# A change to a kernel

A Trainium2 kernel in raw Bass for eight cores. Each change is traced through the code before it is run; then its result is given, and at the end why.

## The inputs

From the reference program:

~~~python
D_MODEL = 1024
BATCH = 16
SEQ = 2048
DEPTH = 1
N_MEM = 256
D_CONV = D_MODEL
CONV_WIDTH = 3
FOX_HEAD_DIM = 128
FOX_HEADS = D_MODEL // FOX_HEAD_DIM
FOX_WIDTH = FOX_HEADS * FOX_HEAD_DIM
XA_HEADS = 4
XA_HEAD_DIM = D_MODEL // XA_HEADS
XA_WIDTH = XA_HEADS * XA_HEAD_DIM
D_FF = -(-8 * D_MODEL // (3 * 256)) * 256
Q_BLOCK = 128
EPS = 1e-6
IN_SPLITS = (D_CONV, D_CONV, D_CONV, FOX_WIDTH, FOX_WIDTH, FOX_WIDTH, XA_WIDTH,
             D_MODEL, D_MODEL, D_MODEL, FOX_HEADS)
IN_COLS = sum(IN_SPLITS)
def setup_inputs(seed: int = 0) -> dict:
    key = jax.random.key(seed)
    ks = jax.random.split(key, 24)
    f32 = jnp.float32
    nrm = lambda k, shape, fan: jax.random.normal(k, shape, f32) * fan ** -0.5
    gain = lambda k, shape: 1.0 + 0.02 * jax.random.normal(k, shape, f32)
    L = DEPTH
    return {
        "x": jax.random.normal(ks[0], (BATCH, SEQ, D_MODEL), f32),
        "mem": jax.random.normal(ks[1], (BATCH, N_MEM, D_MODEL), f32),
        "norm1_g": gain(ks[2], (L, D_MODEL)),
        "w_in": nrm(ks[3], (L, D_MODEL, IN_COLS), D_MODEL),
        "conv_w": nrm(ks[4], (L, CONV_WIDTH, D_CONV), CONV_WIDTH),
        "conv_b": 0.02 * jax.random.normal(ks[5], (L, D_CONV), f32),
        "fox_f_bias": 2.0 + 2.0 * jax.random.uniform(ks[6], (L, FOX_HEADS), f32),
        "fox_q_g": gain(ks[7], (L, FOX_HEAD_DIM)),
        "fox_k_g": gain(ks[8], (L, FOX_HEAD_DIM)),
        "mem_norm_g": gain(ks[9], (L, D_MODEL)),
        "w_mem_kv": nrm(ks[10], (L, D_MODEL, 2 * XA_WIDTH), D_MODEL),
        "xa_q_g": gain(ks[11], (L, XA_HEAD_DIM)),
        "xa_k_g": gain(ks[12], (L, XA_HEAD_DIM)),
        "w_br_conv": nrm(ks[13], (L, D_CONV, D_MODEL), D_CONV),
        "w_br_fox": nrm(ks[14], (L, FOX_WIDTH, D_MODEL), FOX_WIDTH),
        "w_br_xa": nrm(ks[15], (L, XA_WIDTH, D_MODEL), XA_WIDTH),
        "w_o": nrm(ks[16], (L, D_MODEL, D_MODEL), D_MODEL),
        "norm2_g": gain(ks[17], (L, D_MODEL)),
        "w_ffn_in": nrm(ks[18], (L, D_MODEL, 2 * D_FF), D_MODEL),
        "w_ffn_out": nrm(ks[19], (L, D_FF, D_MODEL), D_FF),
    }
~~~

## The kernel

This version passes the check below. Parts that the changes do not touch are left out, as marked.

~~~python
import math
from contextlib import ExitStack
import numpy as np
import concourse.bass as bass
import concourse.mybir as mybir
from concourse.bass_utils import run_bass_kernel_spmd
F32 = mybir.dt.float32
BF16 = mybir.dt.bfloat16
AF = mybir.ActivationFunctionType
ALU = mybir.AluOpType
N_CORES = 8
D = 1024
S = 2048
NB = 2
NT = S // 128
KC = D // 128
NMEM = 256
DFF = 2816
NF = DFF // 128
IN_COLS = 10248
OFF_CB, OFF_CC, OFF_CV, OFF_FQ, OFF_FK, OFF_FV, OFF_XQ, OFF_GA, OFF_GB, OFF_GC, OFF_FF = (
    0, 1024, 2048, 3072, 4096, 5120, 6144, 7168, 8192, 9216, 10240)
EPS = 1e-6
NEG = -30000.0
V_STEP = 130
V_END = 8 * NT * V_STEP
BOUNDARY_SHARE = 3.0
SCALE_FOX = 1.0 / math.sqrt(128.0)
SCALE_XA = 1.0 / 16.0
GATE_OFF = {"fox": OFF_GB, "conv": OFF_GA, "xa": OFF_GC}
FOX_BLOCKS = [(qb, j) for qb in range(4) for j in range(4 * qb + 4)]
class Engine:
    def __init__(self, e):
        self.e = e
        self.passed = {}
    def wait_ge(self, sem, value):
        if self.passed.get(id(sem), 0) < value:
            self.passed[id(sem)] = value
            self.e.wait_ge(sem, value)
def weave(main, side, every):
    out = []
    side = list(side)
    n = 0
    for chunk in main:
        out.append(chunk)
        n += 1
        if side and n % every == 0:
            out.append(side.pop(0))
    return out + side
def norm_front(i):
    return [("nsq", i), ("nln", i), ("nrs", i), ("xn", i)]
def turned_by_dma(i):
    which, b, t = i
    return which == "1" and b > 0 or which == "2" and t >= 8
def norm_back(i):
    return [("dtr", i)] if turned_by_dma(i) else [("tr", i), ("tre", i)]
def order_norm1(b):
    out = []
    for t in range(NT):
        loads_ = range(3) if t == 0 else range(t + 2, min(t + 3, NT))
        out.append([("xload", ("1", b, n)) for n in loads_] + norm_front(("1", b, t))
                   + (norm_back(("1", b, t - 1)) if t else []))
    out.append(norm_back(("1", b, NT - 1)))
    return out
def order_v(b):
    out = []
    for t in range(NT):
        out.append(([("vones", b)] if t == 0 else []) + [("mm", ("v", b, t, 0)), ("vev0", (b, t)), ("mm", ("v", b, t, 1)), ("vev1", (b, t)),
                    ("wf", (b, t))])
    return out
def order_first_head(b):
    units = [(which, T) for T in range(4) for which in (0, 1)]
    decay = {1: [("lfadd", b), ("lfexp", b), ("lfln", b)], 3: [("dz", b), ("dzev", b)],
             4: [("dc", b), ("dcev", b)], 5: [("de", b), ("deev", b), ("bias", b)]}
    out = []
    for u in range(len(units) + 1):
        chunk = []
        if u < len(units):
            k = ("kq", b, 0) + units[u]
            chunk += [("mm", k), ("sq", k)] + ([("kqn", k)] if units[u][0] == 0 else [])
        if u > 0:
            k = ("kq", b, 0) + units[u - 1]
            chunk += [("ss", k), ("rln", k), ("rs", k)] + ([("kqn", k)] if units[u - 1][0] == 1 else [])
        out.append(chunk + decay.get(u, []))
    return out
def fox_filler(b, h):
    out = []
    due = {}
    def add(key, behind):
        out.append([("part", key)])
        out.append([("mm", key)])
        for late, what in behind:
            due.setdefault(len(out) - 1 + late, []).extend(what)
    def unit(which, T):
        k = ("kq", b, h + 1, which, T)
        if which == 0:
            add(k, [(0, [("sq", k), ("kqn", k)]), (2, [("ss", k), ("rln", k), ("rs", k)])])
        else:
            add(k, [(0, [("sq", k)]), (2, [("ss", k), ("rln", k)]), (3, [("rs", k), ("kqn", k)])])
    for T in range(4):
        k = (b, h, T)
        if h < 7:
            unit(0, T)
        add(("cc",) + k, [(0, [("ccev", k)])])
        taps = [("tap2", k)], [("tap1", k)], [("tap0", k)]
        if h < 7:
            behind = [(1, taps[0]), (2, taps[1]), (3, taps[2])]
        else:
            behind = [(1, taps[0] + taps[1]), (2, taps[2])]
        add(("cv",) + k, [(0, [("uhead", k), ("umul", k)])] + behind)
        if h < 7:
            unit(1, T)
        add(("cb",) + k, [(0, [("yconv", k)])])
    for n in sorted(due):
        if n < len(out):
            out[n] = [s for s in due[n] if s[0] == "ss"] + out[n] + [s for s in due[n] if s[0] != "ss"]
        else:
            out.append(due[n])
    return out
def order_fox(b):
    seq = [(h, i) for h in range(8) for i in range(len(FOX_BLOCKS))]
    out = [[("qk", (b, 0, 0)), ("exp", (b, 0, 0)), ("qk", (b, 0, 1)), ("exp", (b, 0, 1))]]
    late = []
    for h in range(8):
        filler = fox_filler(b, h)
        share = [BOUNDARY_SHARE if j == 4 * qb + 3 else 1.0 for qb, j in FOX_BLOCKS]
        total, so_far, given = sum(share), 0.0, 0
        for i, (qb, j) in enumerate(FOX_BLOCKS):
            chunk = [("pv", (b, h, i))] + (late.pop(0) if late else [])
            if j == 4 * qb + 3:
                k = (b, h, qb)
                chunk += [("orec", k), ("onorm", k + (0,)), ("onorm", k + (1,))]
                late = [[("ytr", k), ("yfox", k)]]
            n = h * len(FOX_BLOCKS) + i + 2
            if n < len(seq):
                chunk += [("qk", (b,) + seq[n]), ("exp", (b,) + seq[n])]
            so_far += share[i]
            upto = round(len(filler) * so_far / total)
            for piece in filler[given:upto]:
                chunk += piece
            given = upto
            out.append(chunk)
    return out + late
def order_merge(b, name):
    out = []
    for f in range(KC):
        for T in range(4):
            k = (name, b, f, T)
            chunk = [("mm", ("gate",) + k), ("gsig", k), ("mm", ("proj",) + k), ("gmul", k)]
            if name != "fox":
                chunk.append(("madd", k))
            out.append(chunk)
    return out
def order_mem(b):
    i = [("m", b, t) for t in range(2)]
    out = [norm_front(i[0]), norm_front(i[1]), norm_back(i[0]), norm_back(i[1])]
    for hx in range(4):
        k = [("mk", b, hx, c) for c in range(2)]
        out.append([("mm", k[0]), ("sq", k[0]), ("mm", k[1]), ("sq", k[1])])
        out.append([("ss", ("mk", b, hx)), ("rln", ("mk", b, hx)), ("rs", ("mk", b, hx)),
                    ("kqn", k[0]), ("kqn", k[1])])
    for half in range(2):
        for mt in range(2):
            out.append([("mm", ("mv", b, half, mt)), ("mvev", (b, half, mt))])
    return out
def xq_products(b, hx, T):
    return [step for c in range(2) for step in (("mm", ("xq", b, hx, c, T)), ("sq", ("xq", b, hx, c, T)))]
def xq_norm(b, hx, T):
    k = ("xq", b, hx, T)
    return [("ss", k), ("rln", k), ("rs", k)] + [("kqn", ("xq", b, hx, c, T)) for c in range(2)]
def order_xa(b):
    seq = [(hx, T) for hx in range(4) for T in range(4)]
    out = []
    for n in range(1, len(seq) + 2):
        chunk = []
        if n < len(seq):
            chunk += xq_products(b, *seq[n])
        if 0 <= n - 1 < len(seq):
            for mc in range(2):
                k = (b,) + seq[n - 1] + (mc,)
                chunk += [("xqk", k), ("xexp", k)]
        if n >= 2:
            k = (b,) + seq[n - 2]
            chunk += [("xl", k), ("xlln", k), ("xlrec", k)]
            for c in range(2):
                chunk += [("xpv", k + (c,)), ("yxa", k + (c,))]
        if n < len(seq):
            chunk += xq_norm(b, *seq[n])
        out.append(chunk)
    return out
def order_wo(b):
    def mms(t):
        return [("mm", ("wo", b, t, 0)), ("mm", ("wo", b, t, 1))]
    def sums(t):
        i = ("2", b, t)
        return [("woadd", (b, t, 0)), ("woadd", (b, t, 1)), ("x1st", (b, t)), ("nsq", i), ("nln", i), ("nrs", i)]
    out = [mms(0) + mms(1) + sums(0)]
    for t in range(NT):
        chunk = []
        if t + 2 < NT:
            chunk += mms(t + 2)
        if t + 1 < NT:
            chunk += sums(t + 1)
        chunk.append(("xn", ("2", b, t)))
        if t + 5 < NT:
            chunk.append(("xload", ("2", b, t + 5)))
        if t:
            chunk += norm_back(("2", b, t - 1))
        out.append(chunk)
    out.append(norm_back(("2", b, NT - 1)))
    return out
def order_ffn_in(b, hb):
    out = []
    for f in range(NF):
        for T2 in range(2):
            k = (b, hb, f, T2)
            out.append([("mm", ("fg",) + k), ("silu", k), ("mm", ("fu",) + k), ("fmul", k)])
    return out
def order_ffn_out(b, hb):
    tiles = [(half, tl) for half in range(2) for tl in range(8)]
    out = [[("yload", (b, hb) + tiles[n]) for n in range(3)]]
    for n, tile in enumerate(tiles):
        k = (b, hb) + tile
        out.append(([("yload", (b, hb) + tiles[n + 3])] if n + 3 < len(tiles) else [])
                   + [("mm", ("fo",) + k), ("foadd", k), ("ost", k)])
    return out
def order_all():
    chunks = []
    for b in range(NB):
        if b == 0:
            n1 = order_norm1(0)
            v = order_v(0)
            chunks += n1[:3] + v[:1] + [[("cols", 0), ("colsev", 0)]] + weave(n1[3:], v[1:], 1)
        else:
            chunks += order_v(b)
        chunks += order_first_head(b) + order_fox(b)
        merge = order_merge(b, "fox")
        chunks += merge[:28] + [[("xload", ("m", b, 0)), ("xload", ("m", b, 1))]] + merge[28:]
        merge = order_merge(b, "conv")
        chunks += weave(merge[:28], order_mem(b), 1) + weave(merge[28:], [xq_products(b, 0, 0), xq_norm(b, 0, 0)], 1)
        xa, merge = order_xa(b), order_merge(b, "xa")
        chunks += xa[:-2] + merge[:1] + xa[-2:-1] + merge[1:2] + xa[-1:]
        chunks += [[("xload", ("2", b, t)) for t in range(5)]] + merge[2:]
        wo = order_wo(b)
        chunks += wo[:10] + weave(order_ffn_in(b, 0), wo[10:], 5)
        rest = order_ffn_out(b, 0) + order_ffn_in(b, 1) + order_ffn_out(b, 1)
        chunks += weave(rest, order_norm1(b + 1), 4) if b + 1 < NB else rest
    return [step for chunk in chunks for step in chunk]
def build_program():
    nc = bass.Bass("TRN2", target_bir_lowering=False)
    def din(name, shape):
        return nc.dram_tensor(name, shape, F32, kind="ExternalInput").ap()
    x_d = din("x", [NB * S, D])
    mem_d = din("mem", [NB * NMEM, D])
# ... lines 255 to 275 left out
    out_d = nc.dram_tensor("out", [NB * S, D], F32, kind="ExternalOutput").ap()
# ... lines 277 to 282 left out
    def stationary_chunks(kind, b, rest, p, src, c0):
        return {(kind, b) + rest + (p,): (8, src[:, c0 + p * 256:c0 + (p + 1) * 256])}
# ... lines 285 to 306 left out
    def chunks_of(k):
# ... lines 308 to 313 left out
        if what == "kq":
            _, b, h, which, T = k
            return [("kq"[which], b, h // 2)]
        if what in ("xq", "mk"):
            return [k[:3]]
# ... lines 319 to 330 left out
    def cast_key(c):
        if c[0] in ("fg", "fu"):
            return (c[0], c[3])
        return (c[0],) + c[3:] if c[0] == "fo" else None
    loads = sorted(opens, key=lambda c: (opens[c], chunks_of(steps[opens[c]][1]).index(c)))
    casts = []
    for c in loads:
        if cast_key(c) and cast_key(c) not in casts:
            casts.append(cast_key(c))
    cast_of = {cast_key(c): c for c in reversed(loads) if cast_key(c)}
    scratch = {key: nc.dram_tensor("w_" + "_".join(str(x) for x in key), [128, 2048], BF16, kind="Internal").ap()
               for key in casts}
    W_PLACES = [("B", i) for i in range(6)], [("U", i) for i in range(4)], [("Z", i) for i in range(5)]
    w_place, w_value, w_free = {}, {}, {}
    w_count, held = {}, {}
    for c in loads:
        what, b = c[0], c[1]
        if c == ("k", b, 0) and b:
            for place_ in W_PLACES[1]:
                held[place_] = (steps.index(("mm", ("fu", b - 1, 1, NF - 1, 1))), None)
# ... lines 351 to 353 left out
        allowed = (W_PLACES[1] if what in ("k", "q") else W_PLACES[0] + W_PLACES[2]
                   if what in ("fg", "fu", "fo") or what == "v" and b else W_PLACES[0])
        p = min(allowed, key=lambda x: held.get(x, (-1, None))[0])
        w_free[c] = held.get(p)
        assert w_free[c] is None or w_free[c][0] < opens[c]
        w_place[c] = p
        held[p] = (closes[c], c)
        w_count[p] = w_count.get(p, 0) + 16
        w_value[c] = w_count[p]
    place, before = {}, {}
    users = {}
    def take(step, ring, at, freed_by):
        place[step] = at
        before[step] = users.get((ring, at))
        users[(ring, at)] = freed_by
    turn = {}
    def next_of(name, of):
        turn[name] = turn.get(name, -1) + 1
        return of[turn[name] % len(of)]
    TR = 7
# ... lines 374 to 379 left out
    G_RING = ("G", (5, 6, 7))
    mm_ring = {"kq": G_RING, "cc": G_RING, "cv": G_RING, "cb": G_RING, "mk": ("mk", (4, 5)), "mv": ("mk", (4, 5)),
               "wo": ("wo", (3, 4, 5, 6)), "fg": ("F", (0, 1, 2)), "fu": ("F", (0, 1, 2))}
    XA_RING = ("X", (4, 5, 6, 7))
    begun = set()
    for step in steps:
# ... lines 386 to 393 left out
        elif kind == "tr":
            take(step, "bank", TR, ("tre", k))
        elif kind == "wf" and k[1] == 0:
            take(step, "bank", 4, ("lfadd", k[0]))
        elif kind in ("dz", "dc", "de"):
# ... lines 399 to 407 left out
        elif kind == "xl":
            take(step, "bank", next_of(*XA_RING), ("xlln", k))
        elif kind == "pv" and FOX_BLOCKS[k[2]][1] == 0:
            qb = FOX_BLOCKS[k[2]][0]
            take(step, "bank", 3, ("onorm", (k[0], k[1], qb, 0)))
# ... lines 413 to 429 left out
        elif kind == "rln":
            end = k if k[0] == "kq" else k[:3] + (1,) + k[3:]
            if k[0] != "kq" or k[3] == 1:
                take(step, "tmp", next_of("tmp01", (0, 1)), ("kqn", end))
        elif kind == "xlln":
# ... lines 435 to 476 left out
    with ExitStack() as es:
        def sb(name, shape, dt):
            return es.enter_context(nc.sbuf_tensor(name, shape, dt))
        def ps(name, shape, dt):
            return es.enter_context(nc.psum_tensor(name, shape, dt))
        def semaphore(name):
            return es.enter_context(nc.semaphore(name))
        sem = {kind: semaphore("s_" + kind) for kind in per_kind if kind not in ("part", "xload", "yload", "x1st", "ost", "dtr")}
        s_dtr = [semaphore(f"dtr{i}") for i in range(2)]
        s_w = {p: semaphore(f"dw{p[0]}{p[1]}") for ps_ in W_PLACES for p in ps_}
        s_x = [semaphore(f"dx{i}") for i in range(5)]
        s_y = [semaphore(f"dy{i}") for i in range(4)]
        s_gt, s_wf = semaphore("dgt"), semaphore("dwf")
        s_cast = [semaphore("dcast0"), semaphore("dcast1")]
        s_consta, s_constb = semaphore("dconstA"), semaphore("dconstB")
        s_rawcols = semaphore("s_rawcols")
        s_ones, s_ident = semaphore("s_ones"), semaphore("s_ident")
        def at(kind, what):
            return sem[kind], nth[(kind, what)]
        def transposed(i):
            if turned_by_dma(i):
                s, value = dtr_value[i]
                return s_dtr[s], value
            return at("tre", i)
        regions = [sb("R0", [128, 16384], BF16), sb("R1", [128, 16384], BF16)]
        fm = [r[:].rearrange("p (a b) -> p a b", a=KC) for r in regions]
        VYC = sb("VYC", [128, V_END + 16384], BF16)
# ... lines 504 to 507 left out
        W = sb("W", [128, 6 * 2048], BF16)
# ... lines 509 to 542 left out
        def H(b):
            return fm[b % 2]
        def G(b):
            return fm[(b + 1) % 2]
        def V_tile(h, j):
            c0 = (h * NT + j) * V_STEP
            return VYC[:, c0:c0 + 129]
        def o_block(q):
            return bank[3 + q // 2][:, (q % 2) * 129:(q % 2 + 1) * 129]
        def o_pair(half):
            return bank[3 + half][:, 0:258].rearrange("p (a b) -> p a b", b=129)
        def yfox_tile(h):
            c0 = (h - 1) * NT * V_STEP
            return Q0[:] if h == 0 else VYC[:, c0:c0 + 2048]
        def yq_tile(k):
            t = tmps[place[("orec", k)]]
            return t[:, 0:256].bitcast(BF16), t[:, 256:260]
        def chunk_tile(c):
            where, i = w_place[c]
            if where == "B":
                flat = W[:, i * 2048:(i + 1) * 2048]
            elif where == "U":
                flat = regions[(c[1] + 1) % 2][:, 8192 + i * 2048:8192 + (i + 1) * 2048]
            else:
                flat = VYC[:, 22528 + i * 2048:22528 + (i + 1) * 2048]
            return flat.rearrange("p (a b) -> p a b", a=4 if c[0] in ("v", "wo", "mv", "fo") else 8)
        def col(i):
            return cols[:, i:i + 1]
        def kq_tile(b, which, h):
            s = 2 * (h % 2) + which
            return regions[(b + 1) % 2][:, s * 2048:(s + 1) * 2048]
        def key_scales(h, T):
            return key_scale[:, (h % 2) * NT + T * 4:(h % 2) * NT + T * 4 + 4]
        def xq_tile(hx):
            c0 = 8192 + (hx % 2) * 4096
            return VYC[:, c0:c0 + 4096].rearrange("p (a b) -> p a b", a=2)
        def tcols(T):
            return slice(T * 512, (T + 1) * 512)
        def norm_dst(i):
            which, b, t = i
            return (memT_v if which == "m" else H(b))[:, :, t * 128:(t + 1) * 128]
        def rms_tile(step):
            return tmps[place[step]]
        def slot_of_norm(i):
            return sts[place[("nsq", i)]]
        def tmp_of(kind, k):
            return tmps[place[(kind, k)]]
# ... lines 590 to 594 left out
        def sync_program(e):
# ... lines 596 to 598 left out
            for step in steps:
                kind, k = step
                if kind == "xload":
                    which, b, t = k
                    if gain_no[(which, b)] > n_gain:
                        if n_gain:
                            e.wait_ge(*at("xn", final_xn[n_gain]))
# ... lines 606 to 608 left out
                    free = before[step]
                    if free and free[0] == "xn":
                        e.wait_ge(*at(*free))
                    if value > 16:
                        e.wait_ge(s_x[s], value - 16)
                    src = (mem_d[b * NMEM + t * 128:b * NMEM + (t + 1) * 128, :] if which == "m"
                           else x_d[b * S + t * 128:b * S + (t + 1) * 128, :])
                    if free and free[0] == "x1st":
                        e.wait_ge(*at("xn", ("2",) + free[1]))
                    if s >= 3:
# ... lines 619 to 626 left out
                elif kind == "dtr":
                    which, b, t = k
                    e.wait_ge(*at("xn", k))
                    if which == "1":
                        e.wait_ge(*at("mm", ("wo", b - 1, NT - 1, 1)))
                    else:
# ... lines 633 to 663 left out
        def pool_program(e):
            e = Engine(e)
            def cast(keys, s):
                for key in keys:
                    kcn, src = chunks[cast_of[key]]
                    dst = scratch[key][:, 0:kcn * 2048 // (4 if key[0] in ("v", "wo", "mv", "fo") else 8)]
                    nc.gpsimd.dma_start(out=dst.rearrange("p (a b) -> p a b", a=kcn),
                                        in_=src.rearrange("(kc p) n -> p kc n", p=128)).then_inc(s, 16)
# ... lines 672 to 674 left out
            for c in loads:
# ... lines 676 to 687 left out
                if c == ("v", 0, 1, 1):
                    src = w_in[:, OFF_FF:OFF_FF + 8].rearrange("(kc p) n -> p kc n", p=128)
                    nc.gpsimd.dma_start(out=wf_sb[:], in_=src).then_inc(s_wf, 16)
                if c[0] in ("k", "q", "cc", "cv", "cb") and c[1] == 0 and c[2]:
                    cast(ffn_left[:4], s_cast[0])
                    ffn_left = ffn_left[4:]
                if c[0] in ("gate", "proj") and c[1] == 0:
                    cast(others_left[:4], s_cast[1])
                    others_left = others_left[4:]
# ... lines 697 to 699 left out
        N_CONSTB = 16 * 11
        def tensor_program(e):
            e = Engine(e)
            def group(out, pairs, s):
                n = len(pairs)
                for i, (l, r) in enumerate(pairs):
                    m = nc.tensor.matmul(out, lhsT=l, rhs=r, start=(i == 0), stop=(i == n - 1))
                m.then_inc(s, 1)
            def operands(k):
# ... lines 709 to 732 left out
                if what == "kq":
                    _, b, f, which, T = k
                elif what == "xq":
                    _, b, hx, f, T = k
# ... lines 737 to 748 left out
            for step in steps:
                kind, k = step
                free = before.get(step)
                if kind in ("ss", "tr", "wf", "dz", "dc", "de", "cols", "qk", "xqk", "xpv", "xl", "pv", "ytr") and free:
                    e.wait_ge(*at(*free))
                if kind in ("part", "mm"):
# ... lines 755 to 790 left out
                elif kind == "ss":
# ... lines 792 to 798 left out
                    for tile in tiles:
                        e.wait_ge(*at(*tile))
                    if k[0] == "kq" and k[3] == 0:
                        for i in range(4):
                            m = nc.tensor.matmul(bank[place[step]][:, i:i + 1],
# ... lines 804 to 853 left out
                elif kind == "pv":
                    b, h, i = k
                    qb, j = FOX_BLOCKS[i]
                    p = pbs[place[("exp", k)]]
                    if j == 0 and before[("pv2", k)]:
                        e.wait_ge(*at(*before[("pv2", k)]))
                    e.wait_ge(*at("exp", k))
                    e.wait_ge(*at("vones", b))
                    e.wait_ge(*at("vev1", (b, j)))
                    for q in range(max(j - 4 * qb, 0), 4):
                        m = nc.tensor.matmul(o_block(q), lhsT=p[:, q * 128:(q + 1) * 128], rhs=V_tile(h, j),
                                             start=(j == 0 and q % 2 == 0), stop=(j == 4 * qb + q),
                                             skip_group_check=True)
                    m.then_inc(sem["pv"], 1)
# ... lines 868 to 893 left out
        def scalar_program(e):
# ... lines 895 to 906 left out
            for step in steps:
# ... lines 908 to 931 left out
                elif kind == "tre":
                    which, b, t = k
                    e.wait_ge(*at("tr", k))
                    if which == "2":
                        e.wait_ge(*at("mm", ("gate", "xa", b, 7, 3)))
                    elif which == "m":
                        e.wait_ge(*at("mm", ("proj", "fox", b, 7, 3)))
                    act(out=norm_dst(k), in_=bank_tr[:], func=AF.Copy).then_inc(sem["tre"], 1)
# ... lines 940 to 965 left out
                elif kind == "rln":
                    n = NMEM if k[0] == "mk" else 512
                    e.wait_ge(*at("ss", k))
                    if free:
                        e.wait_ge(*at(*free))
                    if k[0] == "kq" and k[3] == 0:
                        _, b, h, _, T = k
                        if h >= 2 or b:
                            e.wait_ge(*at("exp", (b, h - 2, 39) if h >= 2 else (b - 1, h + 6, 39)))
                        act(out=key_scales(h, T), in_=bank[place[("ss", k)]][:, 0:4], func=AF.Ln, scale=1.0 / 128,
# ... lines 976 to 979 left out
                elif kind == "rs":
                    n = NMEM if k[0] == "mk" else 512
                    e.wait_ge(*at("rln", k))
                    if k[0] == "kq" and k[3] == 0:
                        t = key_scales(k[2], k[4])
                        act(out=t, in_=t, func=AF.Exp, scale=-0.5).then_inc(sem["rs"], 1)
# ... lines 986 to 1039 left out
        def vector_program(e):
# ... lines 1041 to 1045 left out
            for step in steps:
                kind, k = step
                free = before.get(step)
                if kind == "xn":
                    which, b, t = k
                    s, value = xt_value[("xload", k)]
                    e.wait_ge(s_gt, 16 * gain_no[(which, b)])
                    e.wait_ge(*at("nrs", k))
                    if free:
                        e.wait_ge(*(transposed(free[1]) if free[0] == "dtr" else at(*free)))
                    if which == "2":
                        e.wait_ge(*at("woadd", (b, t, 1)))
                    else:
# ... lines 1059 to 1112 left out
                elif kind == "kqn":
                    what = k[0]
                    e.wait_ge(*at("colsev", 0))
                    if what == "kq":
                        _, b, h, which, T = k
                        r = ("rln", k)
                        dst, g, n = kq_tile(b, which, h)[:, tcols(T)], col(38), 512
                        if h >= 2:
                            e.wait_ge(*at("qk", (b, h - 2, 39)))
# ... lines 1122 to 1128 left out
                    else:
# ... lines 1130 to 1134 left out
                        else:
                            e.wait_ge(*at("mm", ("proj", "fox", b, 7, 3)))
                    if what == "kq" and which == 0:
                        e.wait_ge(*at("mm", k))
                        e.wait_ge(*at("sq", k))
# ... lines 1140 to 1161 left out
                elif kind == "yfox":
                    b, h, qb = k
                    e.wait_ge(*at("ytr", k))
                    if h == 0 and b:
                        for s in range(4):
                            e.wait_ge(s_y[s], ost_value[(b - 1, s)])
# ... lines 1168 to 1265 left out
            def _(e):
                sync_program(e)
            @block.scalar
            def _(e):
                scalar_program(e)
            @block.vector
            def _(e):
                vector_program(e)
            @block.tensor
            def _(e):
                tensor_program(e)
            @block.gpsimd
            def _(e):
                pool_program(e)
    return nc
_NC_CACHE = {}
def _consts():
    ident = np.eye(128, dtype=np.float32)
    s = np.arange(128)
    utri = (s[:, None] <= s[None, :]).astype(np.float32)
    j = s // 8
    h = s % 8
    same_h = h[:, None] == h[None, :]
    mjj = (same_h & (j[:, None] < j[None, :])).astype(np.float32)
    mjji = (same_h & (j[:, None] <= j[None, :])).astype(np.float32)
    mneg = np.where(s[:, None] > s[None, :], NEG, 0.0).astype(np.float32)
    return {"c_ident": ident, "c_utri": utri, "c_mjj": mjj, "c_mjji": mjji, "c_mneg": mneg}
# ... lines 1293 to 1330 left out
~~~

## The check

Each version is built for the chip and then run in the instruction-level simulator with its race detector on. The run must end, and the outputs must be finite and agree with the reference within bounds. A version can fail by a data race, a semaphore race, a deadlock, NaN or inf, wrong values, a read of memory that it has not written, or a refusal by the build. The simulator fills memory that was never written with NaN and refuses most reads of bytes that still belong to an earlier tile.

## Change 1, to the kernel above

~~~diff
--- before.py
+++ after.py
@@ -51,7 +51,7 @@
     return [("nsq", i), ("nln", i), ("nrs", i), ("xn", i)]
 def turned_by_dma(i):
     which, b, t = i
-    return which == "1" and b > 0 or which == "2" and t >= 8
+    return which == "1" and b > 0 or which == "2" and t >= 4
 def norm_back(i):
     return [("dtr", i)] if turned_by_dma(i) else [("tr", i), ("tre", i)]
 def order_norm1(b):
~~~

### Trace

1. The diff has one hunk: `which == "2" and t >= 8` becomes `t >= 4`. Tiles `("2", b, 4..7)`, four per batch and eight in all, move from a PE transpose into bank `TR = 7` with a ScalarE copy (`tr`, `tre`) to a `dtr` DMA issued in `sync_program`. The source is the normalised `xn` tile; the destination is H(b), columns 512 to 1023. The counts of `tr`, `tre` and `s_dtr` change. No shape, space or new buffer changes.

2. Step order. `norm_back` gives `[("dtr", i)]`. `order_wo` chunk t=0 has no back step; t=1 gives tr/tre of tile 0; t=4 gives tr/tre of tile 3; t=5 now gives dtr of tile 4; t=8 gives dtr of tile 7. The last chunk gives dtr of tile 15. `wo[:10]` holds the first chunk and t=0 to 8, so dtr 4 to 7 all precede `order_ffn_in(b, 0)` in `steps`.

3. Can sync block in a circle? In chunk t=5 the steps relevant here are x1st 6, xn 5, xload 10 and dtr 4. The dtr waits `at("xn", k)` for tile 4, and xn 4 lies one chunk earlier. xload 10, behind an x1st user, waits xn of that earlier tile (`("2",) + free[1]`), with five loads issued before the phase: slot user tile 5, xn 5. A wait of xn 5 on a reused source slot would name an older tile's back step, issued on sync in an earlier chunk. No printed wait points forwards, so no cycle appears.

4. Is the source slot safe? VectorE's xn has `transposed(free[1]) if free[0] == "dtr" else at(*free)`. A tile after 4 reusing its slot waits the complete DMA count, provided the allocation records a dtr as freer; that recording is left out. The existing tiles 8 to 15 and all of `("1", 1, t)` already use such entries. The cut changes only the boundary: tile 3 is freed through the PE path, tile 4 through the DMA path, where formerly that was 7 and 8. Both forms are printed.

5. Is the destination free? H(b) is still read by the xa gate until `("mm", ("gate", "xa", b, 7, 3))`; the ScalarE `tre` for "2" waits that. The dtr prints `if which == "1": ... else:` with the else body left out. Tiles 4 to 7 write the same kind of H(b) columns as 8 to 15, later than all gate steps in `steps`. Sync also waits xn 4, which follows woadd 4, itself behind the wo products of PE. The order list has the last merge chunk of xa before `order_wo`, and PE matmuls complete in program order. Therefore xn 4 transitively follows the last gate matmul, whatever the unseen wait says. That closes the overwrite.

6. Does the FFN wait for the new writers? hb=0 reads tiles 0 to 7; T2=0 takes 512 columns, tiles 0 to 3, and T2=1 tiles 4 to 7. The cut at 4 falls exactly on that edge. The PE wait is in a left-out part of `tensor_program`. `transposed(i)` selects `s_dtr` or `tre` by the same predicate, so a caller using it follows the change. A literal `at("tre", ("2", b, 7))` would fail at the lookup, but no printed line contains one.

7. Semaphores. Per batch the "2" dtr count goes from 8 to 12; with 16 for `("1", 1, t)` the total is 40, not 32. `dtr_value` is computed in hidden lines. If the two semaphores alternate, the additional counts are even, so parity is unchanged. The Trainium skill warns that two DMAs in flight on one semaphore can satisfy a count early; whether a same-semaphore predecessor is waited for is unseen here, though the same regime already runs over tiles 8 to 15.

8. Transpose rules. All dtr are issued from sync, one stream, so the Trainium skill's corruption between two transposing streams does not arise from printed code. `xn` tile of bf16 into SBUF, 128 partitions, is the same form as for tile 8: legal.

9. Bank 7. Fewer `tr` steps use it; `take(step, "bank", TR, ("tre", k))` runs only over existing steps, so the next user inherits `("tre", ("2", b, 3))`, which exists. The bank's order is kept.

10. Weighing: no printed fault. The riskiest new access is the FFN read of columns 512 to 1023 of H(b), closed as far as visible by `transposed`; the residual risk is a hidden wait tied to tile 7 or 8. A pass is the forecast.

Verdict before the run: it passes the check (chance of passing: 80 in 100).

### Result

The version passed the check. It also gave the right result on a Trainium2 chip.

## Why change 1 passed

A near version deadlocked:

~~~text
DeadlockException: Deadlock detected!
simulate(): machine quiescent with 5 timeline(s) still parked — deadlock:
  Core 0: PE waits for SP, SP waits for PE.
  Core 0: PE is stuck at I-15407 (EventSemaphore, just before kernel.py:788): dtr1 (Sem158) is 0 and must be >= 16. SP I-99 (DmaTransposeAnt, kernel.py:635) would add 16, but comes 3 instructions after I-96, where SP is stuck; 21 more instructions would add to it.
  Core 0: SP is stuck at I-96 (EventSemaphore, just before kernel.py:635): s_mm (Sem107) is 266 and must be >= 427. PE I-15416 (Matmult, kernel.py:788) would add 1, but comes 9 instructions after I-15407, where PE is stuck; 1069 more instructions would add to it.
[cut]
~~~

From that version to this one:

~~~diff
--- before.py
+++ after.py
@@ -52,5 +52,5 @@
 def turned_by_dma(i):
     which, b, t = i
-    return which == "1" and b > 0 or which == "2" and t >= 4 or which == "m"
+    return which == "1" and b > 0 or which == "2" and t >= 4
 def norm_back(i):
     return [("dtr", i)] if turned_by_dma(i) else [("tr", i), ("tre", i)]
~~~

The new risk is on the sync queue: tiles 4 to 7 of `"2"` now wait there, and a wait on matmuls that themselves need the transpose would stop both engines. The else body of the `dtr` branch is left out, but the near version's message gives its count: SP waits for s_mm >= 427.

Counting batch 0's `mm` steps: 32 `v`, 8 first head, 152 fox, 64 fox merge, 64 conv merge, 12 mem, 32 `xq`, and 63 of the xa merge make 427. That is `("gate", "xa", 0, 7, 3)`, the same wait that `tre` prints for `"2"`.

With `or which == "m"`, mem tiles entered that branch. PE stopped at 266: 256 plus five conv chunks of two, just before the first `mk` product, waiting for dtr1 >= 16. The gate at 427 comes after `mk` on PE, so neither could move.

For `which == "2"` the gate precedes every `wo` product in `steps`. The `xn` that `dtr` also awaits follows `woadd`, so 427 is already reached. The deciding rule comes from the code's order: a queue may wait only on work that does not need its own later instruction. Batch 1 and the version itself are shown by the pass.

The trace in hindsight. The forecast was right. Step 5 decided it: the last xa gate precedes `order_wo`, so the hidden wait is met and the overwrite is excluded. Step 3 asked the right question of a circle between sync and the other engines.

One clause of step 3 is false: in batch 0 the back step that frees a slot for `xn` 5 is not "issued on sync in an earlier chunk". Tiles 0 to 3, and every earlier norm of that batch, are turned by `tr` and `tre` on PE and ScalarE. Tile 4 alone is turned on sync, and its `dtr` stands in the same chunk behind `xload` 10, so a single source slot would have closed a circle, which the pass rules out. The conclusion of step 3 stands. Steps 2 and 7 recount correctly: dtr 4 to 7 lie inside `wo[:10]`, and 40 transposes replace 32.

Steps 3, 4, 6, 7 and 8 rest partly on left-out lines: the `xn` slot count and its recorded freer, the FFN wait, `dtr_value`, and the bf16 source. The pass settles these for this version in the simulator; the separate chip run also gave the right result. The near version's count identifies the hidden gate wait that step 5 left open.

To carry over. When a step moves to another engine's queue, count the semaphore value its branch waits for and check that the producer reaches it without needing that step; a branch written for one tile kind may wait on work that lies behind another kind.
